# A change to a kernel

A Trainium2 kernel in raw Bass for eight cores. Each change is traced through the code before it is run; then its result is given, and at the end why.

## The inputs

From the reference program:

~~~python
D_MODEL = 1024
BATCH = 8
SEQ = 2048
DEPTH = 1
DEC_BATCH = 128
DEC_SEQ = 4
PAST_LEN = 16384
PAGE_SIZE = 128
N_META = 16
POOL_WINDOWS = (2, 4, 8, 16)
N_POOL_GROUPS = len(POOL_WINDOWS)
POOL_W = D_MODEL // 2
POOL_GC = POOL_W // N_POOL_GROUPS
POOL_BUF = max(POOL_WINDOWS) - 1
CONV_W = D_MODEL - POOL_W
CONV_HEADS = 4
CONV_K = 3
CONV_BUF = CONV_K - 1
MIX_W = POOL_W + CONV_W
IN_W = POOL_W + 3 * CONV_W
D_FF = 4 * D_MODEL
EPS = 1e-6
kernel_name = "hymba_pool_shortconv_decode_step"
def setup_inputs(seed: int = 0) -> dict:
    key = jax.random.key(seed)
    ks = jax.random.split(key, 16)
    f32 = jnp.float32
    n = lambda k, s, sc: jax.random.normal(k, s, f32) * sc
    return {
        "x_prompt": n(ks[0], (BATCH, SEQ, D_MODEL), 1.0),
        "x_sample": n(ks[1], (DEC_BATCH, DEC_SEQ, D_MODEL), 1.0),
        "state_pool": n(ks[2], (DEPTH, DEC_BATCH, POOL_BUF, POOL_W), 1.0),
        "state_conv": n(ks[3], (DEPTH, DEC_BATCH, CONV_BUF, CONV_W), 1.0),
        "meta_tokens": n(ks[4], (N_META, D_MODEL), 1.0),
        "norm1_g": 1.0 + n(ks[5], (DEPTH, D_MODEL), 0.05),
        "w_in": n(ks[6], (DEPTH, D_MODEL, IN_W), D_MODEL ** -0.5),
        "pool_w": n(ks[7], (DEPTH, N_POOL_GROUPS, POOL_GC, POOL_GC), POOL_GC ** -0.5),
        "pool_scale": 1.0 + n(ks[8], (DEPTH, POOL_W), 0.1),
        "conv_w": n(ks[9], (DEPTH, CONV_K, CONV_W), CONV_K ** -0.5),
        "w_out": n(ks[10], (DEPTH, MIX_W, D_MODEL), MIX_W ** -0.5),
        "norm2_g": 1.0 + n(ks[11], (DEPTH, D_MODEL), 0.05),
        "w1": n(ks[12], (DEPTH, D_MODEL, D_FF), D_MODEL ** -0.5),
        "w2": n(ks[13], (DEPTH, D_FF, D_MODEL), D_FF ** -0.5),
        "final_g": 1.0 + n(ks[14], (D_MODEL,), 0.05),
    }
~~~

## The kernel

This version passes the check below. Parts that the changes do not touch are left out, as marked.

~~~python
import contextlib
import numpy as np
import concourse.bass as bass
import concourse.mybir as mybir
from concourse.bass_utils import run_bass_kernel_spmd
F32 = mybir.dt.float32
BF16 = mybir.dt.bfloat16
U8 = mybir.dt.uint8
ALU = mybir.AluOpType
AF = mybir.ActivationFunctionType
N_CORES = 8
D = 1024
# ... lines 13 to 18 left out
POOL_WIN = (2, 4, 8, 16)
PROMPT_COLS = (448, 464, 464, 448, 224)
NG = len(PROMPT_COLS)
LAST = NG - 1
SKIP = tuple(NMETA if g == 0 else 0 for g in range(NG))
CSKIP = tuple(NMETA - 2 if g == 0 else 0 for g in range(NG))
SCOLS = tuple(NS if g == LAST else 0 for g in range(NG))
M_OUT = tuple(PROMPT_COLS[g] + SCOLS[g] for g in range(NG))
N_IN = tuple(SKIP[g] + M_OUT[g] for g in range(NG))
NB = max(N_IN)
H = 16
UL = H + max(PROMPT_COLS)
NBLK = 4
NSTEP = NBLK * NG
TM = M_OUT[LAST] // 2
# ... lines 34 to 36 left out
class Engine:
    def __init__(self, queue):
        self.queue = queue
        self.passed = {}
    def wait_ge(self, sem, count):
        if count > self.passed.get(id(sem), 0):
            self.queue.wait_ge(sem, count)
            self.passed[id(sem)] = count
def build_nc():
    nc = bass.Bass("TRN2", target_bir_lowering=False)
    def din(name, shape):
        return nc.dram_tensor(name, list(shape), F32, kind="ExternalInput").ap()
    def dout(name, shape):
        return nc.dram_tensor(name, list(shape), F32, kind="ExternalOutput").ap()
    xg = [din("x%d" % g, [4, 128, 2, N_IN[g]] if g < 2 else [128, 8, N_IN[g]]) for g in range(NG)]
# ... lines 52 to 54 left out
    win0_d = din("win0", [4, 128, 2, 4, 128])
# ... lines 56 to 79 left out
    X_OFF, X = [], []
# ... lines 81 to 95 left out
    ONES32 = carve(128 * 4, F32)
# ... lines 97 to 103 left out
    UB = carve(4 * UL * 4, F32, "p (c n) -> p c n", c=4)
# ... lines 105 to 118 left out
    SQ = [carve(2 * NB * 4, F32, "p (t n) -> p t n", t=2) for _ in range(2)]
    ACC = carve(2 * NB * 4, F32, "p (t n) -> p t n", t=2)
# ... lines 121 to 127 left out
    STG = [carve(4096, F32, "p (k n) -> p k n", k=2, at=o) for o in [X_OFF[2] + 4096 * j for j in range(3)] + [X_OFF[3] + 8192]]
    U1 = carve(4 * UL * 4, F32, "p (c n) -> p c n", c=4, at=X_OFF[3])
    assert 4 * NB * 4 <= 8 * N_IN[2] * 2 and 4 * UL * 4 <= 8192 <= 8 * N_IN[3] * 4 - 4096
    RSD = [[carve(NB * 4, F32, at=X_OFF[4] + (2 * g + j) * NB * 4) for j in range(2)] for g in range(2)]
# ... lines 132 to 145 left out
    SQ4 = (SQ[0], SQ[1], ACC, CV0)
    psall = nc.alloc_psum_tensor("psall", [128, 4096], F32).ap()
    PSP = [psall[:, i * 1024:(i + 1) * 1024].rearrange("p (t n) -> p t n", t=2) for i in range(4)]
    def ubuf(g):
        return U1 if g == 1 else UB
# ... lines 151 to 168 left out
    for kind, g, p in ROUND:
# ... lines 170 to 182 left out
    def pair(kind, g, p):
        return PLACE[kind, g, p]
# ... lines 185 to 190 left out
    def norm_src(v, k0, k1):
        return X[v][:, k0:k1, :] if v < 5 else xcols(v % 5, k0, k1)
    def norm_n(v):
        return N_IN[v] if v < 5 else M_OUT[v % 5]
# ... lines 195 to 203 left out
    def tail_pair(p):
        return PSP[(p + 1) % 2]
# ... lines 206 to 208 left out
    with contextlib.ExitStack() as st:
        def sem(name):
            return st.enter_context(nc.semaphore(name))
        cst_in, pwf_in, sp_in, sc_in = sem("cst_in"), sem("pwf_in"), sem("sp_in"), sem("sc_in")
        x_in = [[sem("x%d_%d_in" % (g, j)) for j in range(4)] if g < 2 else sem("x%d_in" % g) for g in range(NG)]
        win0_in = [sem("win0_%d_in" % j) for j in range(4)]
        win_in = [None] + [[sem("win%d_%d_in" % (q, c)) for c in range(4)] for q in range(1, 4)]
        wout_in = [sem("wout%d_in" % j) for j in range(2)]
        w1_in = [[sem("w1_%d_%d_in" % (i, h)) for h in range(2)] for i in range(2)]
        w2_in = [sem("w2_%d_in" % p) for p in range(4)]
        npp_out, nps_out, ncp_out, ncs_out, y_out = sem("npp_out"), sem("nps_out"), sem("ncp_out"), sem("ncs_out"), sem("y_out")
        ones_set, ones32_set, zero_set, psc_set = sem("ones_set"), sem("ones32_set"), sem("zero_set"), sem("psc_set")
        gained_v, gained_a, first_sq, first_sum = sem("gained_v"), sem("gained_a"), sem("first_sq"), sem("first_sum")
        cast_v, cast_a = sem("cast_v"), sem("cast_a")
# ... lines 223 to 228 stand in the diff
        u_halo, scan0_done, scan_done, ws_kept, pool0_done, pool_done, spool = (sem("u_halo"), sem("scan0_done"), sem("scan_done"), sem("ws_kept"),
                                                                                 sem("pool0_done"), sem("pool_done"), sem("spool"))
        tap = [sem("tap%d" % c) for c in range(4)]
        stap = [sem("stap%d" % c) for c in range(4)]
        z_halo = [sem("z_halo%d" % c) for c in range(4)]
        pws_set, wout_folded = sem("pws_set"), sem("wout_folded")
        sq_done, sum_chain, hi_done, ln_done, rs_done, applied = sem("sq_done"), sem("sum_chain"), sem("hi_done"), sem("ln_done"), sem("rs_done"), sem("applied")
        t_added, t_sq, t_sum, t_gain_a, t_gain_p, t_ln, t_rs, t_scaled = (sem("t_added"), sem("t_sq"), sem("t_sum"), sem("t_gain_a"), sem("t_gain_p"),
                                                                          sem("t_ln"), sem("t_rs"), sem("t_scaled"))
# ... lines 238 to 244 stand in the diff
                return z_done, 2 * g + p + 1
            if kind == "b":
                return y_done, 2 * g + p + 1
            if kind == "f":
                return relu_done, relus(g) + p + 1
            return {"o": x_mixed, "d": x_added}[kind], 4 * g + p + 1
        def hidden(i):
            on_v = sum(v <= i for v in SQUARE_V)
            if i // 4 in SEVEN:
                return squared_a, relus(i // 4 + 1) - on_v
            return (squared_v, on_v) if i in SQUARE_V else (squared_a, relus(i // 4) + i % 4 + 1 - on_v)
# ... lines 256 to 261 stand in the diff
            e.wait_ge(cast_v, 4)
            e.wait_ge(cast_a, 4)
            queue.dma_start(out=X[2], in_=xg[2]).then_inc(x_in[2], 16)
            e.wait_ge(pool0_done, 2)
            e.wait_ge(pool_done, 6)
            e.wait_ge(u_halo, 4)
            queue.dma_start(out=X[3], in_=xg[3]).then_inc(x_in[3], 16)
# ... lines 269 to 271 left out
            queue.dma_start(out=X[4], in_=xg[4]).then_inc(x_in[4], 16)
# ... lines 273 to 275 left out
            L = H + PROMPT_COLS[LAST]
            e.wait_ge(u_out_a, 6)
            queue.dma_start(out=npp, in_=UB[:, :, L - 15:L]).then_inc(npp_out, 16)
            e.wait_ge(us_out, 2)
# ... lines 280 to 292 left out
            for j in range(2):
                e.wait_ge(t_scaled, j + 1)
                queue.dma_start(out=yg[LAST][0, j], in_=OUT[0][:, 4 * j:4 * j + 4, :]).then_inc(y_out, 16)
            e.wait_ge(t_scaled, 3)
            queue.dma_start(out=yg[LAST][1, 0], in_=OUT[1][:, 0:4, :]).then_inc(y_out, 16)
# ... lines 298 to 303 left out
        def _(queue):
            e = Engine(queue)
            def claim(kind, g, p):
                for before in BEFORE[kind, g, p]:
# ... lines 308 to 311 left out
                if kind == "d" and g == FOURTH[0] and p == 2:
                    e.wait_ge(applied, 64)
                if kind != "s":
                    return PSP[PLACE[kind, g, p]]
            def warm(n):
                for _ in range(n):
                    queue.matmul(out=PSP[2][:, 1, 0:128], lhsT=ONES, rhs=ONES, start=True, stop=True)
# ... lines 319 to 333 stand in the diff
                    e.wait_ge(cast_a, j + 1)
                for c in range(4):
                    ps = claim("u", g, c // 2) if j == 0 and c % 2 == 0 else PSP[pair("u", g, c // 2)]
                    for k in (2 * j, 2 * j + 1):
                        gained(g, k)
                        ins = queue.matmul(out=ps[:, c % 2, 0:N_IN[g]], lhsT=WIN0K[:, k, c, :], rhs=H2[g][:, k, :], start=(k == 0), stop=(k == 7))
                    if j == 3 and c % 2 == 1:
                        ins.then_inc(u_full, 1)
            def stat(v):
# ... lines 343 to 348 left out
                queue.matmul(out=PSP[3][:, v % 2, 0:n], lhsT=ONES, rhs=HI[:, 0:n], start=True, stop=False)
                queue.matmul(out=PSP[3][:, v % 2, 0:n], lhsT=ONES, rhs=LO[:, 0:n], start=False, stop=True).then_inc(stat_full, 1)
            def fold(q):
                e.wait_ge(pws_set, q + 1)
                e.wait_ge(wout_in[0], 16)
                if q == 0:
                    e.wait_ge(rs_done, 4)
                else:
                    e.wait_ge(wout_folded, q)
# ... lines 358 to 364 stand in the diff
                ps = claim(kind, g, p)
                for t in range(2):
                    c = 2 * p + t
                    if q:
                        e.wait_ge(win_in[q][c], 16)
# ... lines 370 to 375 stand in the diff
                                           start=(k == 0), stop=(k == 7))
                    if t == 0 and fold_at is not None:
                        fold(fold_at)
                ins.then_inc(full, 1)
            def mixed_chunk(g, k):
                if k == 0:
                    e.wait_ge(pool0_done, g + 1)
                    if g == LAST:
                        e.wait_ge(spool, 1)
                elif k < 4:
                    e.wait_ge(pool_done, 3 * g + k)
                    if g == LAST:
# ... lines 388 to 395 left out
            def out_proj(g, p, stat_at=None):
# ... lines 397 to 400 left out
                for part in parts:
                    for t in range(2):
                        d = 2 * p + t
                        for k in part:
                            if stat_at is not None and stat_at[0:2] == (t, k):
                                stat(stat_at[2])
# ... lines 407 to 410 left out
            def up(i, p, stat_at=None):
# ... lines 412 to 456 left out
            def down(i, p, stat_at=None):
# ... lines 458 to 461 left out
                for t in range(2):
                    for f in range(8):
                        if stat_at is not None and stat_at[0:2] == (t, f):
                            stat(stat_at[2])
# ... lines 466 to 469 left out
            def tail_up(half, p):
                lo, h = half * TM, p // 2
                ps = claim("f", NSTEP - 1 + half, p)
                for t in range(2):
                    f = 2 * (p % 2) + t
                    for k in range(8):
                        ins = queue.matmul(out=ps[:, t, 0:TM], lhsT=W1H[1][h][:, k, f * 128:(f + 1) * 128], rhs=H2[LAST][:, k, lo:lo + TM],
# ... lines 477 to 492 left out
            def tail_stat(half):
                out = PSP[2][:, half, 0:TM]
                e.wait_ge(t_sum, (3, 4)[half])
                parts = (0, 2, 3) if half else (0,)
                for p in parts:
                    if p:
                        e.wait_ge(t_sq, 4 * half + p + 1)
                    for t in range(2):
# ... lines 501 to 520 stand in the diff
            in_proj("b", 0, 0, b_full)
            in_proj("c", 1, 1, c_full)
            in_proj("b", 0, 1, b_full)
            in_proj("h", 1, 0, h_full, fold_at=0)
            fold(1)
            in_proj("h", 1, 1, h_full, fold_at=2)
# ... lines 527 to 529 left out
            for p in range(2):
                in_proj("b", 1, p, b_full)
            out_proj(1, 0, stat_at=(0, 1, 2))
            out_proj(1, 1)
            out_proj(1, 2)
            out_proj(1, 3, stat_at=(1, 4, 3))
            in_proj("u", 2, 0, u_full)
            in_proj("u", 2, 1, u_full, stat_at=(1, 4, 4))
            for kind, full in (("c", c_full), ("h", h_full), ("b", b_full)):
                for p in range(2):
                    in_proj(kind, 2, p, full)
            for p in range(2):
                in_proj("u", 3, p, u_full)
            for p in range(2):
                in_proj("c", 3, p, c_full)
            in_proj("h", 3, 0, h_full)
            in_proj("h", 3, 1, h_full, stat_at=(0, 3, 5))
            for p in range(2):
                in_proj("b", 3, p, b_full)
            for p in range(4):
                out_proj(2, p)
            for p in range(2):
                in_proj("u", 4, p, u_full)
            in_proj("c", 4, 0, c_full, stat_at=(0, 5, 6))
            in_proj("c", 4, 1, c_full)
            for p in range(2):
                in_proj("h", 4, p, h_full)
            out_proj(3, 0)
            out_proj(3, 1, stat_at=(1, 6, 7))
# ... lines 559 to 597 left out
        def add_squares(e, queue, v, j):
# ... lines 599 to 603 left out
            queue.tensor_tensor(out=ACC[:, :, 0:n], in0=ACC[:, :, 0:n], in1=SQ[j % 2][:, :, 0:n], op=ALU.add).then_inc(sum_chain, 1)
        def fold_sum(e, queue, v):
            n = norm_n(v)
            e.wait_ge(sum_chain, chain(v) + 3)
            queue.tensor_tensor(out=ACC[:, 0, 0:n], in0=ACC[:, 0, 0:n], in1=ACC[:, 1, 0:n], op=ALU.add).then_inc(sum_chain, 1)
        def low_part(e, queue, v):
            n = norm_n(v)
            e.wait_ge(hi_done, v - 1)
            e.wait_ge(stat_full, v)
            queue.tensor_tensor(out=LO[:, 0:n], in0=ACC[:, 0, 0:n], in1=HI[:, 0:n], op=ALU.subtract).then_inc(sum_chain, 1)
        def conv_rms(e, queue, g, c):
# ... lines 615 to 617 left out
            e.wait_ge(rs_done, 2 * g + 1)
            queue.tensor_tensor(out=cv, in0=cv, in1=RSD[g][0][:, SKIP[g]:SKIP[g] + n], op=ALU.mult).then_inc(tap[c], 1)
        def pool0(e, queue, g):
            u, L = ubuf(g), H + PROMPT_COLS[g]
            u_there(e, g, 0)
            if g >= 2:
                e.wait_ge(o_full, 4 * (g - 2) + 4)
            queue.tensor_tensor(out=MD[g % 2][:, 0, 0:PROMPT_COLS[g]], in0=u[:, 0, H - 1:L - 1], in1=u[:, 0, H:L], op=ALU.subtract).then_inc(pool0_done, 1)
        def u_there(e, g, p):
            e.wait_ge(*(u_out_v, 2 * g + p + 1) if g < 2 else (u_out_a, 2 * (g - 2) + p + 1))
# ... lines 628 to 630 left out
        def spool_add(e, queue, c, level):
            L, Hh, step = 304, 240, 16 << level
            lo = Hh - (POOL_WIN[c] - 2) * 16 + 16 * sum(2 << i for i in range(level))
            src = UBS[:, c, :] if level == 0 else PT[(level - 1) % 2]
            e.wait_ge(us_out, c // 2 + 1)
# ... lines 636 to 639 left out
            queue.tensor_tensor(out=PT[level % 2][:, lo:L], in0=src[:, lo:L], in1=src[:, lo - step:L - step], op=ALU.add).then_inc(spool, 1)
# ... lines 641 to 643 left out
        def free_a2(e, i, p):
# ... lines 645 to 652 left out
            elif i == 1:
# ... lines 654 to 657 left out
        def _(queue):
            e = Engine(queue)
            def gain(g, k):
                e.wait_ge(cst_in, 16)
                e.wait_ge(x_in[g][k // 2], 16)
                queue.tensor_scalar(out=H2[g][:, k:k + 1, :], in0=X[g][:, k:k + 1, :], scalar1=g1T[:, k:k + 1], scalar2=None, op0=ALU.mult).then_inc(gained_v, 1)
            def halves(g, j, sq, after=0):
                n = N_IN[g]
                t = SQ4[j]
                e.wait_ge(first_sq, sq)
                e.wait_ge(first_sum, after)
                queue.tensor_tensor(out=t[:, 0, 0:n], in0=t[:, 0, 0:n], in1=t[:, 1, 0:n], op=ALU.add).then_inc(first_sum, 1)
            def add_square(j, sq, after):
                n = N_IN[1]
# ... lines 672 to 677 stand in the diff
            def scaled_out(g, p, dst, lo, hi, off, power, done):
                kind = "u" if done is u_out_v else "c"
                r = RSD[g][power - 1][:, lo:hi]
# ... lines 681 to 692 stand in the diff
                if g == 0:
                    scaled_out(0, p, ZB[:, 2 * p:2 * p + 2, CSKIP[0]:n], CSKIP[0], n, CSKIP[0], 2, c_out_v)
                else:
                    scaled_out(1, p, CT[:, 2 * p:2 * p + 2, 0:n], 0, n, 0, 2, c_out_v)
            def z_out(g, p):
                c0, lo, n = 2 * p, (0 if g == 0 else H) + CSKIP[g], PROMPT_COLS[g] + SKIP[g] - CSKIP[g]
                ps = PSP[pair("h", g, p)]
                z = ZB[:, c0:c0 + 2, lo:lo + n]
# ... lines 701 to 706 left out
                ins = queue.tensor_tensor(out=z, in0=ps[:, :, 0:n], in1=y, op=ALU.mult)
                if SCOLS[g]:
                    zs = ZBS[:, c0:c0 + 2, 32:96]
                    e.wait_ge(cs_out, p + 1)
                    ins = queue.tensor_tensor(out=zs, in0=ps[:, :, n:n + NS], in1=zs, op=ALU.mult)
                ins.then_inc(z_done, 1)
            def scan0(c):
                w, i = POOL_WIN[c], c - 1
                e.wait_ge(zero_set, 1)
                e.wait_ge(u_out_v, c // 2 + 1)
# ... lines 717 to 719 left out
                queue.tensor_tensor_scan(out=PT[i % 2][:, H - w:H], data0=UB[:, c, H - w:H], data1=ZERO[:, 0:w], initial=0.0,
                                         op0=ALU.add, op1=ALU.subtract).then_inc(scan0_done, 1)
            def scan(g, c):
                w, L, i = POOL_WIN[c], H + PROMPT_COLS[g], 3 * g + c - 1
                u = ubuf(g)[:, c, :]
                s = PT[i % 2]
                u_there(e, g, c // 2)
                if g == 0:
                    e.wait_ge(scan0_done, c)
                    first = s[:, H - 1:H]
                else:
                    e.wait_ge(ws_kept, i - 2)
                    if g < LAST or c == 1:
                        e.wait_ge(ws_kept, i - 1)
                    e.wait_ge(pool_done, i - 1)
                    first = WS[:, c:c + 1]
                if g == LAST and c > 1:
                    e.wait_ge(spool, SPOOL[c])
                queue.tensor_tensor_scan(out=s[:, H:L], data0=u[:, H:L], data1=u[:, H - w:L - w], initial=first, op0=ALU.add, op1=ALU.subtract).then_inc(scan_done, 1)
            def pool(g, c):
# ... lines 740 to 743 left out
                queue.scalar_tensor_tensor(out=MD[g % 2][:, c, 0:L - H], in0=ubuf(g)[:, c, H:L], scalar=-float(w), in1=PT[i % 2][:, H:L],
                                           op0=ALU.mult, op1=ALU.add).then_inc(pool_done, 1)
            def spool0():
                e.wait_ge(us_out, 1)
                e.wait_ge(sp_in, 16)
                e.wait_ge(o_full, 12)
                queue.tensor_tensor(out=MD[0][:, 0, PROMPT_COLS[LAST]:M_OUT[LAST]], in0=UBS[:, 0, 224:288], in1=UBS[:, 0, 240:304], op=ALU.subtract).then_inc(spool, 1)
            def spool_end(c):
                levels = c + 1
                e.wait_ge(spool, SPOOL[c] + levels + 1)
                queue.tensor_tensor(out=MD[0][:, c, PROMPT_COLS[LAST]:M_OUT[LAST]], in0=PT[(levels - 1) % 2][:, 240:304], in1=PT[levels % 2][:, 240:304],
                                    op=ALU.add).then_inc(spool, 1)
            def conv_tap(g, c, j):
# ... lines 757 to 759 left out
                queue.scalar_tensor_tensor(out=cv, in0=ZB[:, c, H - 2 + j:H - 2 + j + n], scalar=cw[:, j, c:c + 1], in1=cv, op0=ALU.mult, op1=ALU.add).then_inc(tap[c], 1)
            def conv_stap(c, j):
# ... lines 762 to 764 left out
                queue.scalar_tensor_tensor(out=cv, in0=ZBS[:, c, 16 * j:16 * j + NS], scalar=cw[:, j, c:c + 1], in1=cv, op0=ALU.mult, op1=ALU.add).then_inc(stap[c], 1)
            def y_out_pair(g, p):
                c0, n = 2 * p, M_OUT[g]
                e.wait_ge(b_full, 2 * g + p + 1)
                for c in (c0, c0 + 1):
                    e.wait_ge(tap[c], taps(g + 1))
                    if g == LAST:
                        e.wait_ge(stap[c], 3)
                if g >= 2:
                    e.wait_ge(o_full, 4 * (g - 2) + 4)
                queue.tensor_tensor(out=MD[g % 2][:, 4 + c0:6 + c0, 0:n], in0=PSP[pair("b", g, p)][:, :, 0:n], in1=cvbuf(g, p)[:, :, 0:n], op=ALU.mult).then_inc(y_done, 1)
            def add_mixed(g, p):
                x = xcols(g, 2 * p, 2 * p + 2)
                e.wait_ge(o_full, 4 * g + p + 1)
                queue.tensor_tensor(out=x, in0=PSP[pair("o", g, p)][:, :, 0:M_OUT[g]], in1=x, op=ALU.add).then_inc(x_mixed, 1)
            def add_mlp(i, p):
# ... lines 781 to 783 left out
                queue.tensor_tensor(out=x, in0=PSP[pair("d", i, p)][:, :, 0:M_OUT[g]], in1=x, op=ALU.add).then_inc(x_added, 1)
            def apply(v, k):
                g, n = v % 5, norm_n(v)
                e.wait_ge(rs_done, 4 + v - 1)
# ... lines 788 to 795 left out
                queue.scalar_tensor_tensor(out=norm_dst(v, k), in0=norm_src(v, k, k + 1), scalar=norm_gain(v)[:, k:k + 1],
                                           in1=PSP[3][:, v % 2, 0:n].unsqueeze(1), op0=ALU.mult, op1=ALU.mult).then_inc(applied, 1)
# ... lines 798 to 810 left out
            def sum_x(i, j):
# ... lines 812 to 816 left out
                e.wait_ge(stat_full, 10)
                e.wait_ge(m_full, 14 * seven(i))
                queue.tensor_tensor(out=XSUM[i >= 15][j][:, :, 0:h], in0=p, in1=q, op=op).then_inc(xs_summed, 1)
            def combine(i, u):
# ... lines 821 to 825 left out
                queue.tensor_tensor(out=c21, in0=G, in1=c21, op=ALU.add).then_inc(combined, 1)
# ... lines 827 to 829 left out
                queue.tensor_tensor(out=c22, in0=B, in1=c11, op=ALU.add).then_inc(combined, 1)
# ... lines 831 to 834 left out
                queue.tensor_tensor(out=c22, in0=G, in1=c22, op=ALU.add).then_inc(combined, 1)
                e.wait_ge(m_full, 7 * n + 7)
                queue.tensor_tensor(out=c11, in0=B, in1=c11, op=ALU.add).then_inc(combined, 1)
# ... lines 838 to 840 left out
            def square(i, p, m, lo, n):
# ... lines 842 to 844 left out
                queue.tensor_tensor(out=A2[m][:, 2 * p:2 * p + 2, lo:lo + n], in0=r, in1=r, op=ALU.mult).then_inc(squared_v, 1)
            def tail_add(half, p):
                i = 4 * half + p
                x = X[LAST][:, 2 * p:2 * p + 2, half * TM:half * TM + TM]
                e.wait_ge(t_full, i + 1)
                queue.tensor_tensor(out=x, in0=tail_pair(p)[:, :, 0:TM], in1=x, op=ALU.add).then_inc(t_added, 1)
            def tail_scale(half, j):
# ... lines 852 to 856 left out
                queue.tensor_tensor(out=y, in0=y, in1=PSP[2][:, half, 0:TM].unsqueeze(1).to_broadcast([128, 4, TM]), op=ALU.mult).then_inc(t_scaled, 1)
            queue.memset(ONES, 1.0 / D).then_inc(ones_set, 1)
            queue.memset(ONES32, 1.0 / D).then_inc(ones32_set, 1)
            queue.memset(ZERO, 0.0).then_inc(zero_set, 1)
            e.wait_ge(cst_in, 16)
            for c in range(4):
                queue.tensor_scalar(out=PSC[:, c:c + 1], in0=psc[:, c:c + 1], scalar1=1.0 / POOL_WIN[c], scalar2=None, op0=ALU.mult).then_inc(psc_set, 1)
            for j in range(4):
                gain(0, 2 * j)
                gain(0, 2 * j + 1)
                halves(0, j, j + 1)
            cast_win0(1)
            cast_win0(2)
# ... lines 870 to 892 stand in the diff
            c_out(0, 1)
            pool(0, 3)
            scan(1, 1)
            z_out(0, 0)
            pool(1, 1)
# ... lines 898 to 904 stand in the diff
            conv_tap(0, 3, 1)
            conv_tap(0, 1, 1)
            conv_tap(0, 2, 2)
            conv_tap(0, 1, 2)
            conv_tap(0, 3, 2)
# ... lines 910 to 917 stand in the diff
            conv_tap(1, 0, 2)
            conv_rms(e, queue, 1, 0)
            z_out(1, 1)
            conv_tap(1, 1, 1)
            conv_tap(1, 2, 1)
# ... lines 923 to 935 left out
            y_out_pair(1, 0)
            low_part(e, queue, 2)
            y_out_pair(1, 1)
# ... lines 939 to 951 left out
            scan(2, 1)
            pool0(e, queue, 2)
            pool(2, 1)
            scan(2, 2)
            scan(2, 3)
# ... lines 957 to 1197 left out
        def _(queue):
            e = Engine(queue)
            def gain(g, k):
                e.wait_ge(cst_in, 16)
                e.wait_ge(x_in[g][k // 2], 16)
                queue.activation(out=H2[g][:, k:k + 1, :], in_=X[g][:, k:k + 1, :], func=AF.Copy, scale=g1T[:, k:k + 1]).then_inc(gained_a, 1)
            def square_piece(g, j):
                e.wait_ge(x_in[g][j], 16)
                if g:
                    e.wait_ge(stat_full, 1)
                queue.activation(out=SQ4[j][:, :, 0:N_IN[g]], in_=X[g][:, 2 * j:2 * j + 2, :], func=AF.Square).then_inc(first_sq, 1)
            def cast_win0(k):
                e.wait_ge(win0_in[k // 2], 16)
                queue.copy(out=WIN0K[:, k].rearrange("p c e -> p (c e)"), in_=STG[k // 2][:, k % 2, :]).then_inc(cast_a, 1)
            def log_rms(v):
                n = norm_n(v)
                e.wait_ge(stat_full, v + 1)
                e.wait_ge(rs_done, 2 * v if v < 2 else v + 2)
                queue.activation(out=RS[:, 0:n], in_=PSP[3][:, v % 2, 0:n], func=AF.Ln, bias=EPS).then_inc(ln_done, 1)
            def rms(v):
                n = norm_n(v)
                e.wait_ge(ln_done, v + 2)
                queue.activation(out=PSP[3][:, v % 2, 0:n], in_=RS[:, 0:n], func=AF.Exp, scale=-0.5).then_inc(rs_done, 1)
            def first_rms(g, power):
                n = N_IN[g]
                e.wait_ge(ln_done, g + 2)
                queue.activation(out=RSD[g][power - 1][:, 0:n], in_=RS[:, 0:n], func=AF.Exp, scale=-0.5 * power).then_inc(rs_done, 1)
            def sq(v, j):
                g, n = v % 5, norm_n(v)
                if v < 5:
                    e.wait_ge(x_in[v], 16)
                elif v < 10:
# ... lines 1230 to 1232 left out
                if v == 2 and j < 3:
                    e.wait_ge(stat_full, 2)
                elif j == 3:
                    e.wait_ge(sum_chain, chain(v) + 1)
                else:
                    e.wait_ge(sum_chain, chain(v - 1) + (5, 3, 2)[j])
                queue.activation(out=(ACC if j == 0 else SQ[j % 2])[:, :, 0:n], in_=norm_src(v, 2 * j, 2 * j + 2), func=AF.Square).then_inc(sq_done, 1)
            def high(v):
                n = norm_n(v)
# ... lines 1242 to 1247 stand in the diff
                if g:
                    r = 0 if g == 1 else g
                    e.wait_ge(pool_done, 3 * r + 2 * p + 1)
                    if p == 0:
                        e.wait_ge(pool0_done, r + 1)
                queue.copy(out=ubuf(g + 1)[:, c0:c0 + 2, 0:H], in_=ubuf(g)[:, c0:c0 + 2, L - H:L]).then_inc(u_halo, 1)
            def keep_ws(g, c):
                L, i = H + PROMPT_COLS[g], 3 * g + c - 1
                e.wait_ge(scan_done, i + 1)
                queue.copy(out=WS[:, c:c + 1], in_=PT[i % 2][:, L - 1:L]).then_inc(ws_kept, 1)
            def tap0(g, c):
                p, n = c // 2, PROMPT_COLS[g]
                e.wait_ge(z_done, 2 * g + p + 1)
                if g == 0:
                    e.wait_ge(stat_full, 2)
                else:
                    e.wait_ge(z_halo[c], g)
                    e.wait_ge(y_done, 7 if g == LAST else 2 * (g - 1) + p + 1)
                queue.activation(out=cvbuf(g, p)[:, c % 2, 0:n], in_=ZB[:, c, H - 2:H - 2 + n], func=AF.Copy, scale=cw[:, 0, c:c + 1]).then_inc(tap[c], 1)
            def stap0(c):
                n = PROMPT_COLS[LAST]
# ... lines 1269 to 1271 left out
            def z_halo_copy(g, c):
                L = H + PROMPT_COLS[g]
                e.wait_ge(tap[c], taps(g) + 3)
                queue.copy(out=ZB[:, c, H - 2:H], in_=ZB[:, c, L - 2:L]).then_inc(z_halo[c], 1)
            def u_out(g, p):
                c0, n = 2 * p, PROMPT_COLS[g]
                ps = PSP[pair("u", g, p)]
                e.wait_ge(u_full, 2 * g + p + 1)
                r = 0 if g == 2 else g - 1
                e.wait_ge(pool_done, 3 * r + 2 * p + 1)
                if p == 0:
                    e.wait_ge(pool0_done, r + 1)
                e.wait_ge(u_halo, 2 * (g - 1) + p + 1)
                queue.copy(out=UB[:, c0:c0 + 2, H:H + n], in_=ps[:, :, 0:n]).then_inc(u_out_a, 1)
                if SCOLS[g]:
                    e.wait_ge(y_done, 8)
                    queue.copy(out=UBS[:, c0:c0 + 2, 240:304], in_=ps[:, :, n:n + NS]).then_inc(us_out, 1)
            def c_out(g, p):
                c0, n = 2 * p, PROMPT_COLS[g]
                ps = PSP[pair("c", g, p)]
                e.wait_ge(c_full, 2 * g + p + 1)
                e.wait_ge(z_halo[c0], g)
                e.wait_ge(z_halo[c0 + 1], g)
                queue.copy(out=ZB[:, c0:c0 + 2, H:H + n], in_=ps[:, :, 0:n]).then_inc(c_out_a, 1)
                if SCOLS[g]:
                    queue.copy(out=ZBS[:, c0:c0 + 2, 32:96], in_=ps[:, :, n:n + NS]).then_inc(cs_out, 1)
# ... lines 1298 to 1301 left out
            def fold_out(q):
                e.wait_ge(fold_full, q + 1)
                queue.copy(out=WOUT[:, q, :].rearrange("p (t n) -> p t n", t=2), in_=PSP[3]).then_inc(wout_folded, 1)
# ... lines 1305 to 1308 left out
            def relu(i, p, n):
# ... lines 1310 to 1314 left out
                queue.activation(out=RB[p % 2][:, :, 0:n], in_=PSP[pair("f", i, p)][:, :, 0:n], func=AF.Relu).then_inc(relu_done, 1)
            def square(i, p, m, lo, n):
                e.wait_ge(relu_done, relus(i) + p + 1)
                free_a2(e, i, p)
                queue.activation(out=A2[m][:, 2 * p:2 * p + 2, lo:lo + n], in_=RB[p % 2][:, :, 0:n], func=AF.Square).then_inc(squared_a, 1)
# ... lines 1320 to 1323 left out
            def take(i, u, j):
# ... lines 1325 to 1331 left out
                queue.copy(out=RT[(0, 2 + u)[j]][:, 0:m], in_=psall[:, 512 * (3 * u + 1 - j):512 * (3 * u + 1 - j) + m]).then_inc(m_out, 1)
# ... lines 1333 to 1364 left out
            def tail_square(half, p):
# ... lines 1366 to 1373 left out
                queue.activation(out=tail_squares(half, p), in_=X[LAST][:, 2 * p:2 * p + 2, half * TM:half * TM + TM], func=AF.Square).then_inc(t_sq, 1)
            def tail_gain(half, k):
                e.wait_ge(t_added, 4 * half + k // 2 + 1)
                queue.activation(out=OUT[half][:, k:k + 1, :], in_=X[LAST][:, k:k + 1, half * TM:half * TM + TM], func=AF.Copy, scale=fgT[:, k:k + 1]).then_inc(t_gain_a, 1)
            def tail_log(half):
                e.wait_ge(stat_full, 15 + half)
                e.wait_ge(*(t_rs, 1) if half else (rs_done, 16))
                queue.activation(out=RS[:, 0:TM], in_=PSP[2][:, half, 0:TM], func=AF.Ln, bias=EPS).then_inc(t_ln, 1)
            def tail_rms(half):
                e.wait_ge(t_ln, half + 1)
                queue.activation(out=PSP[2][:, half, 0:TM], in_=RS[:, 0:TM], func=AF.Exp, scale=-0.5).then_inc(t_rs, 1)
            queue.dma_start(out=CST, in_=cst_d).then_inc(cst_in, 16)
            e.wait_ge(ones32_set, 1)
            queue.activation(out=RS[:, 0:8], in_=ONES32[:, 0:8], func=AF.Ln, bias=EPS).then_inc(ln_done, 1)
            for j in range(4):
                square_piece(0, j)
# ... lines 1390 to 1400 stand in the diff
            gain(1, 3)
# ... lines 1402 to 1409 stand in the diff
            log_rms(1)
            first_rms(1, 1)
            first_rms(1, 2)
            keep_ws(0, 2)
            u_halo_copy(1, 0)
            keep_ws(0, 3)
            u_halo_copy(1, 1)
            keep_ws(1, 1)
            tap0(0, 0)
            for q in range(4):
                scale_pool_w(q)
# ... lines 1421 to 1432 stand in the diff
            fold_out(2)
            z_halo_copy(1, 0)
            fold_out(3)
            tap0(1, 1)
            tap0(1, 2)
# ... lines 1438 to 1460 left out
            u_out(2, 0)
# ... lines 1462 to 1464 left out
            u_out(2, 1)
            keep_ws(2, 1)
            u_halo_copy(2, 0)
            c_out(2, 0)
            keep_ws(2, 2)
            keep_ws(2, 3)
# ... lines 1471 to 1608 left out
            tail_square(1, 3)
            tail_log(1)
            tail_rms(1)
            e.wait_ge(t_scaled, 4)
            queue.dma_start(out=yg[LAST][1, 1], in_=OUT[1][:, 4:8, :]).then_inc(y_out, 16)
# ... lines 1614 to 1625 stand in the diff
            for j in range(2):
                queue.dma_start(out=WOUT[:, 4 * j:4 * j + 4, :], in_=wout_d[j]).then_inc(wout_in[j], 16)
            def load_w1(b, h):
                if b == 0:
                    e.wait_ge(*((u_full, 10), (c_full, 10))[h])
                elif b == 1:
# ... lines 1632 to 1635 left out
            def load_w2(b):
                for p in range(4):
                    if b == 0:
                        e.wait_ge(o_full, 20)
                    else:
                        e.wait_ge(d_full, 4 * (NG * (b - 1) + LAST) + p + 1)
                    queue.dma_start(out=W2B[:, p], in_=w2_d[b, p]).then_inc(w2_in[p], 16)
            def tail_sum(half, p):
                e.wait_ge(t_sq, 4 * half + p + 1)
                e.wait_ge(t_sum, 3 * half + p - 1)
                total = tail_squares(half, 0)
                queue.tensor_tensor(out=total, in0=total, in1=tail_squares(half, p), op=ALU.add).then_inc(t_sum, 1)
# ... lines 1648 to 1653 stand in the diff
            conv_rms(e, queue, 0, 3)
            conv_rms(e, queue, 1, 3)
            fold_sum(e, queue, 2)
            add_squares(e, queue, 3, 3)
            fold_sum(e, queue, 3)
# ... lines 1659 to 1748 left out
~~~

## The check

Each version is built for the chip and then run in the instruction-level simulator with its race detector on. The run must end, and the outputs must be finite and agree with the reference within bounds. A version can fail by a data race, a semaphore race, a deadlock, NaN or inf, wrong values, a read of memory that it has not written, or a refusal by the build. The simulator fills memory that was never written with NaN and refuses most reads of bytes that still belong to an earlier tile. The race detector takes semaphore waits and drains, with what follows from them, as order. Queue order serves between TensorE's matmuls and transposes, except in the row-tile case below; on another engine it does not order a compute instruction's write after an earlier compute instruction's read, whatever the distance. It also counts as data races, when nothing orders them, two engines on one PSUM bank and 32-partition quadrant, reads included; two matmuls from different row tiles of one tiling mode into one bank and quadrant; and two Pool instructions in which different Q7 cores both read or both write the same 16 partitions, the cores being counted from each operand's start partition. A wait on an engine's compute instruction covers its earlier compute instructions. Most reads of SBUF or PSUM bytes last written under another tensor's name are refused, padding included.

## Change 1, to the kernel above

~~~diff
--- before.py
+++ after.py
@@ -223,6 +223,7 @@
         u_full, c_full, h_full, b_full, o_full = sem("u_full"), sem("c_full"), sem("h_full"), sem("b_full"), sem("o_full")
         f_full, d_full, t_full, stat_full, fold_full = sem("f_full"), sem("d_full"), sem("t_full"), sem("stat_full"), sem("fold_full")
         u_out_v, u_out_a, us_out, c_out_v, c_out_a, cs_out = sem("u_out_v"), sem("u_out_a"), sem("us_out"), sem("c_out_v"), sem("c_out_a"), sem("cs_out")
+        u_taken = sem("u_taken")
         z_done, y_done, x_mixed, relu_done, x_added = sem("z_done"), sem("y_done"), sem("x_mixed"), sem("relu_done"), sem("x_added")
         squared_v, squared_a = sem("squared_v"), sem("squared_a")
         w_summed, xs_summed, m_full, m_out, combined = sem("w_summed"), sem("xs_summed"), sem("m_full"), sem("m_out"), sem("combined")
@@ -238,7 +239,7 @@
         block = st.enter_context(nc.Block())
         def emptied(kind, g, p):
             if kind == "u":
-                return (u_out_v, 2 * g + p + 1) if g < 2 else (u_out_a, 2 * (g - 2) + p + 1) if g < LAST else (us_out, p + 1)
+                return (u_out_v, p + 1) if g == 0 else (u_taken, p + 1) if g == 1 else (u_out_a, 2 * (g - 2) + p + 1) if g < LAST else (us_out, p + 1)
             if kind == "c":
                 return (c_out_v, 2 * g + p + 1) if g < 2 else (c_out_a, 2 * (g - 2) + p + 1) if g < LAST else (cs_out, p + 1)
             if kind == "h":
@@ -256,6 +257,12 @@
         @block.sync
         def _(queue):
             e = Engine(queue)
+            for j in range(4):
+                queue.dma_start(out=X[0][:, 2 * j:2 * j + 2, :], in_=xg[0][j]).then_inc(x_in[0][j], 16)
+            for j in range(4):
+                queue.dma_start(out=STG[j], in_=win0_d[j].rearrange("p k c e -> p k (c e)")).then_inc(win0_in[j], 16)
+            for j in range(4):
+                queue.dma_start(out=X[1][:, 2 * j:2 * j + 2, :], in_=xg[1][j]).then_inc(x_in[1][j], 16)
             e.wait_ge(win_in[1][0], 16)
             queue.dma_start(out=PWF, in_=pwt_d).then_inc(pwf_in, 16)
             e.wait_ge(wout_in[1], 16)
@@ -319,15 +326,18 @@
             def gained(g, k):
                 if g == 0:
                     e.wait_ge(gained_v, k + 1)
-                elif k in (1, 4, 6):
-                    e.wait_ge(gained_v, 9 + (1, 4, 6).index(k))
+                elif k in (1, 4, 6, 7):
+                    e.wait_ge(gained_v, 9 + (1, 4, 6, 7).index(k))
                 else:
-                    e.wait_ge(gained_a, 1 + (0, 2, 3, 5, 7).index(k))
+                    e.wait_ge(gained_a, 1 + (0, 2, 3, 5).index(k))
             def first_stat(j):
                 e.wait_ge(first_sum, j + 1)
                 ins = queue.matmul(out=PSP[3][:, 0, 0:N_IN[0]], lhsT=ONES32, rhs=SQ4[j][:, 0, 0:N_IN[0]], start=(j == 0), stop=(j == 3))
                 if j == 3:
                     ins.then_inc(stat_full, 1)
+            def second_stat():
+                e.wait_ge(first_sum, 9)
+                queue.matmul(out=PSP[3][:, 1, 0:N_IN[1]], lhsT=ONES32, rhs=SQ4[0][:, 0, 0:N_IN[1]], start=True, stop=True).then_inc(stat_full, 1)
             def u_step(g, j):
                 if g == 0:
                     e.wait_ge(cast_v, j + 1)
@@ -358,7 +368,7 @@
                 for t in range(2):
                     ins = queue.matmul(out=PSP[3][:, t, :], lhsT=PWS[:, q, :], rhs=WOUT[:, q, t * 512:(t + 1) * 512], start=True, stop=True)
                 ins.then_inc(fold_full, 1)
-            def in_proj(kind, g, p, full, fold_at=None, stat_at=None):
+            def in_proj(kind, g, p, full, fold_at=None, stat_at=None, sum_at=None):
                 q = "uchb".index(kind)
                 skip = {"u": 0, "c": CSKIP[g], "h": CSKIP[g], "b": SKIP[g]}[kind]
                 n = N_IN[g] - skip
@@ -370,6 +380,8 @@
                     for k in range(8):
                         if stat_at is not None and stat_at[0:2] == (t, k):
                             stat(stat_at[2])
+                        if sum_at == (t, k):
+                            second_stat()
                         if g >= 2:
                             e.wait_ge(applied, 8 * (g - 2) + k + 1)
                         ins = queue.matmul(out=ps[:, t, 0:n], lhsT=WIN0K[:, k, c, :] if q == 0 else WIN[q][:, c, k, :], rhs=H2[g][:, k, skip:],
@@ -501,20 +513,18 @@
                         ins = queue.matmul(out=out, lhsT=ONES32, rhs=tail_squares(half, p)[:, t, :], start=(p + t == 0), stop=(p == parts[-1] and t == 1))
                 ins.then_inc(stat_full, 1)
             e.wait_ge(ones_set, 1)
-            warm(60)
+            warm(90)
             e.wait_ge(ones32_set, 1)
             for j in range(4):
                 first_stat(j)
-                warm(8)
+                if j < 3:
+                    warm(8)
             for j in range(4):
                 u_step(0, j)
             for j in range(4):
                 u_step(1, j)
-            e.wait_ge(first_sum, 8)
-            queue.matmul(out=PSP[3][:, 1, 0:N_IN[1]], lhsT=ONES32, rhs=SQ4[0][:, 0, 0:N_IN[1]], start=True, stop=False)
-            queue.matmul(out=PSP[3][:, 1, 0:N_IN[1]], lhsT=ONES32, rhs=SQ4[3][:, 0, 0:N_IN[1]], start=False, stop=True).then_inc(stat_full, 1)
-            for p in range(2):
-                in_proj("c", 0, p, c_full)
+            in_proj("c", 0, 0, c_full)
+            in_proj("c", 0, 1, c_full, sum_at=(0, 4))
             for p in range(2):
                 in_proj("h", 0, p, h_full)
             in_proj("c", 1, 0, c_full)
@@ -672,6 +682,11 @@
                 e.wait_ge(first_sq, sq)
                 e.wait_ge(first_sum, after)
                 queue.tensor_tensor(out=SQ4[0][:, :, 0:n], in0=SQ4[0][:, :, 0:n], in1=SQ4[j][:, :, 0:n], op=ALU.add).then_inc(first_sum, 1)
+            def add_half(t, after):
+                n = N_IN[1]
+                e.wait_ge(first_sq, 8)
+                e.wait_ge(first_sum, after)
+                queue.tensor_tensor(out=SQ4[0][:, 0, 0:n], in0=SQ4[0][:, 0, 0:n], in1=SQ4[3][:, t, 0:n], op=ALU.add).then_inc(first_sum, 1)
             def cast_win0(k):
                 e.wait_ge(win0_in[k // 2], 16)
                 queue.tensor_copy(out=WIN0K[:, k].rearrange("p c e -> p (c e)"), in_=STG[k // 2][:, k % 2, :]).then_inc(cast_v, 1)
@@ -681,12 +696,16 @@
                 e.wait_ge(rs_done, 2 * g + power)
                 queue.tensor_tensor(out=dst, in0=PSP[pair(kind, g, p)][:, :, lo - off:hi - off], in1=r.unsqueeze(1).to_broadcast([128, 2, hi - lo]),
                                     op=ALU.mult).then_inc(done, 1)
-            def u_out(g, p):
-                lo, n = (0 if g == 0 else H), N_IN[g]
-                e.wait_ge(u_full, 2 * g + p + 1)
-                if g == 1:
-                    e.wait_ge(cast_a, 4)
-                scaled_out(g, p, ubuf(g)[:, 2 * p:2 * p + 2, lo:lo + n], 0, n, 0, 1, u_out_v)
+            def u_out(p):
+                n = N_IN[0]
+                e.wait_ge(u_full, p + 1)
+                scaled_out(0, p, UB[:, 2 * p:2 * p + 2, 0:n], 0, n, 0, 1, u_out_v)
+            def scale_u(p):
+                n = N_IN[1]
+                u = U1[:, 2 * p:2 * p + 2, H:H + n]
+                e.wait_ge(u_taken, p + 1)
+                e.wait_ge(rs_done, 3)
+                queue.tensor_tensor(out=u, in0=u, in1=RSD[1][0][:, 0:n].unsqueeze(1).to_broadcast([128, 2, n]), op=ALU.mult).then_inc(u_out_v, 1)
             def c_out(g, p):
                 n = N_IN[g]
                 e.wait_ge(c_full, 2 * g + p + 1)
@@ -870,23 +889,24 @@
             cast_win0(5)
             cast_win0(7)
             gain(1, 1)
-            u_out(0, 0)
-            u_out(0, 1)
+            u_out(0)
+            u_out(1)
             gain(1, 4)
             scan0(1)
             scan0(2)
+            gain(1, 6)
+            gain(1, 7)
             add_square(1, 6, 4)
-            gain(1, 6)
             add_square(2, 7, 5)
-            halves(1, 3, 8, 6)
-            halves(1, 0, 7, 7)
+            halves(1, 0, 7, 6)
+            add_half(0, 7)
+            add_half(1, 8)
             scan(0, 1)
-            pool0(e, queue, 0)
+            c_out(0, 0)
             pool(0, 1)
             scan(0, 2)
-            u_out(1, 0)
-            u_out(1, 1)
-            c_out(0, 0)
+            scale_u(0)
+            scale_u(1)
             scan0(3)
             pool(0, 2)
             scan(0, 3)
@@ -898,7 +918,6 @@
             scan(1, 2)
             z_out(0, 1)
             conv_tap(0, 0, 1)
-            scan(1, 3)
             conv_tap(0, 0, 2)
             c_out(1, 0)
             conv_tap(0, 2, 1)
@@ -910,8 +929,9 @@
             conv_rms(e, queue, 0, 1)
             c_out(1, 1)
             y_out_pair(0, 0)
+            y_out_pair(0, 1)
             pool(1, 2)
-            y_out_pair(0, 1)
+            scan(1, 3)
             pool(1, 3)
             z_out(1, 0)
             conv_tap(1, 0, 1)
@@ -1242,6 +1262,9 @@
                 e.wait_ge(sum_chain, chain(v) + 4)
                 e.wait_ge(stat_full, v)
                 queue.copy(out=HI[:, 0:n], in_=ACC[:, 0, 0:n]).then_inc(hi_done, 1)
+            def take_u(p):
+                e.wait_ge(u_full, 2 + p + 1)
+                queue.copy(out=U1[:, 2 * p:2 * p + 2, H:H + N_IN[1]], in_=PSP[pair("u", 1, p)][:, :, 0:N_IN[1]]).then_inc(u_taken, 1)
             def u_halo_copy(g, p):
                 c0, L = 2 * p, H + PROMPT_COLS[g]
                 e.wait_ge(*(u_out_v, 2 * g + p + 1) if g < 2 else (u_out_a, 2 * (g - 2) + p + 1))
@@ -1390,11 +1413,11 @@
             cast_win0(0)
             e.wait_ge(ln_done, 1)
             log_rms(0)
+            cast_win0(3)
             first_rms(0, 1)
-            cast_win0(3)
-            first_rms(0, 2)
             cast_win0(4)
             cast_win0(6)
+            first_rms(0, 2)
             gain(1, 0)
             square_piece(1, 0)
             gain(1, 2)
@@ -1402,8 +1425,9 @@
             square_piece(1, 1)
             gain(1, 5)
             square_piece(1, 2)
-            gain(1, 7)
             square_piece(1, 3)
+            take_u(0)
+            take_u(1)
             u_halo_copy(0, 0)
             u_halo_copy(0, 1)
             keep_ws(0, 1)
@@ -1421,12 +1445,12 @@
             keep_ws(1, 2)
             tap0(0, 2)
             tap0(0, 3)
-            keep_ws(1, 3)
             z_halo_copy(0, 0)
             tap0(0, 1)
             z_halo_copy(0, 2)
             z_halo_copy(0, 1)
             z_halo_copy(0, 3)
+            keep_ws(1, 3)
             fold_out(0)
             fold_out(1)
             tap0(1, 0)
@@ -1614,12 +1638,7 @@
         @block.gpsimd
         def _(queue):
             e = Engine(queue)
-            for j in range(4):
-                queue.dma_start(out=X[0][:, 2 * j:2 * j + 2, :], in_=xg[0][j]).then_inc(x_in[0][j], 16)
-            for j in range(4):
-                queue.dma_start(out=STG[j], in_=win0_d[j].rearrange("p k c e -> p k (c e)")).then_inc(win0_in[j], 16)
-            for j in range(4):
-                queue.dma_start(out=X[1][:, 2 * j:2 * j + 2, :], in_=xg[1][j]).then_inc(x_in[1][j], 16)
+            e.wait_ge(x_in[1][0], 16)
             for q in range(1, 4):
                 for c in range(4):
                     queue.dma_start(out=WIN[q][:, c:c + 1], in_=win_d[q - 1, c:c + 1].rearrange("c p k e -> p c k e")).then_inc(win_in[q][c], 16)
@@ -1648,6 +1667,7 @@
             def tail_gain(k):
                 e.wait_ge(t_added, 4 + k // 2 + 1)
                 queue.tensor_scalar(out=OUT[1][:, k:k + 1, :], in0=X[LAST][:, k:k + 1, TM:2 * TM], scalar1=fgT[:, k:k + 1], scalar2=None, op0=ALU.mult).then_inc(t_gain_p, 1)
+            pool0(e, queue, 0)
             pool0(e, queue, 1)
             conv_rms(e, queue, 0, 0)
             conv_rms(e, queue, 0, 2)
~~~

### Trace

1. The hunks in order.
- New semaphore `u_taken`. `emptied("u",1,p)` now names `(u_taken, p+1)`.
- The sync queue takes over the loads of X[0], STG and X[1] from gpsimd.
- `gained` for group 1: k in (1,4,6,7) on `gained_v`, (0,2,3,5) on `gained_a`.
- `second_stat` is one matmul behind `first_sum >= 9`, placed inside `in_proj("c",0,1)` at (0,4).
- `warm` counts change.
- Vector: `add_half`, `u_out(p)`, `scale_u(p)`, new order; `pool0(0)` leaves; `scan(1,3)` moves later.
- Scalar: `take_u` writes U1 from PSUM; `gain(1,7)` goes; `first_rms(0,2)` and `keep_ws(1,3)` move.
- gpsimd: waits `x_in[1][0]`, then loads weights; runs `pool0(0)`.

2. Gain counts. Vector does gain(0,0..7), so `gained_v` is 8, then gain(1,1)=9, gain(1,4)=10, gain(1,6)=11, gain(1,7)=12. The index in (1,4,6,7) gives 9, 10, 11, 12. Scalar does 0, 2, (3 in the unprinted-between line `gain(1,3)`), 5, giving 1..4. Both match.

3. The `first_sum` chain. halves(0,j) gives 1..4. Then add_square(1,6,4)=5, add_square(2,7,5)=6, halves(1,0,7,6)=7, add_half(0,7)=8, add_half(1,8)=9. `first_sq` counts: group 0 gives 4, group 1 gives 5..8 for j=0..3. halves(1,0) needs 7 (j=0..2 squared), and add_half needs 8 (j=3). add_half adds SQ4[3][:,0] and [:,1] into SQ4[0][:,0], so the sum is complete: pieces 0+1+2 folded over t, plus both halves of piece 3. `second_stat` waits 9. The value matches the old two-matmul sum.

4. Is SQ4 reuse ordered? Scalar's square_piece(1,j) waits `stat_full >= 1`, after first_stat(3), so earlier readers are done. After second_stat, later overwrites: sq(2,j) waits `stat_full` 2, and tap0(0) waits 2 before writing CV0, which is SQ4[3]. add_half reads SQ4[3] before 9, and second_stat follows 9. Closed by `e.wait_ge(stat_full, 2)`.

5. PSUM of second_stat: PSP[3][:,1], a bank of its own within PSP[3] (512 fp32). Only one matmul, start and stop. Who else uses PSP[3] then? log_rms(0) reads PSP[3][:,0], another bank. `fold` writes PSP[3] later, behind `rs_done >= 4`; rs_done increments come from first_rms(0,1),(0,2),(1,1),(1,2), so 4 arrives after log_rms(1) has read bank 1. Fine.

6. `rs_done` order. first_rms(0,1)=1, first_rms(0,2)=2, first_rms(1,1)=3, (1,2)=4. u_out(p) waits 0+1=1 and reads RSD[0][0]. c_out(0) waits 2. scale_u waits 3 and reads RSD[1][0]. log_rms(1) waits `rs_done` 2 before overwriting RS; first_rms(0,2) reads RS and counts 2. first_rms(0) waits ln_done 2: the priming Ln is 1, log_rms(0) is 2. Consistent.

7. RSD memory: `at=X_OFF[4]`, with X[4] loaded much later. Moving first_rms changes nothing there. U1 sits at X_OFF[3], of size 4*UL*4 with UL = 16+464 = 480, or 7680 bytes. STG[3] is at X_OFF[3]+8192, so U1 does not touch it; STG[0..2] lie at X_OFF[2]. The assert bounds U1 at 8192 and X[3] less 4096. So does dropping `e.wait_ge(cast_a, 4)` in the old u_out matter? Old code waited it for g==1 only. U1's bytes overlap only what lies at X_OFF[3]..+7680. X[2] occupies 8*N_IN[2]*4 = 8*464*4 = 14848 bytes; STG[0..2] cover 12288 from X_OFF[2]. If X_OFF[3] is X_OFF[2]+14848 or elsewhere, no overlap appears. Further, take_u waits `u_full >= 3`, incremented by u_step(1,3), which follows on the tensor queue the u_step(0,3) waits `cast_a` 4 and `cast_v` 4. So the order holds through `e.wait_ge(cast_a, j + 1)` in any case.

8. u_full and PSUM of u(1). u_step(g,3) increments at c=1 and c=3: group 0 gives 1, 2; group 1 gives 3, 4. take_u(p) waits 3+p. It reads PSP[pair("u",1,p)][:, :, 0:464] and writes U1[..., 16:480], n=N_IN[1]=464: shapes match, and `copy` from PSUM on ScalarE is legal. The PSUM release now is `u_taken`, p+1. The claim loop waits `emptied` of the earlier occupants; a vector reader no longer reads that PSUM. Closed.

9. scale_u on Vector: in-place on U1, both inputs in SBUF, fp32, waits `u_taken` and `rs_done` 3. Increments `u_out_v`: u_out(0)=1, u_out(1)=2, scale_u(0)=3, scale_u(1)=4, since Vector alone increments it. Consumers use 2*g+p+1 for g<2: `u_there(1,p)` waits 3, 4.

10. The halo question: u_halo_copy(0,p) on scalar writes U1[..,0:16] from UB after `u_out_v` 1, 2. It is disjoint from the columns 16:480 that scale_u writes. pool0(1) reads u[:,0,H-1:L-1], so it needs the halo: the unseen wait in `u_there` lines is left out (lines 628 to 630), but the function is unchanged. Then u_halo_copy(1,p) reads U1's tail after `u_out_v` 3, 4; it waits the scaled value. Good.

11. u_halo_copy(1,p) writes UB[..,0:16] after waiting r=0 counts: `pool_done` 2p+1 and `pool0_done >= 1`. pool0(0) now runs on Pool and reads UB chunk 0 with H-1:L-1. `pool0_done` is incremented by Pool in order 0 then 1, so both increments come from one engine. Is the count 1 certain to mean pool0(0)? Pool finishes instructions in queue order per core, and a completed instruction needs all eight cores; pool0(0) precedes. The increment of 2 by pool0(1) follows. Could pool0(1)'s increment come before pool0(0)'s? Each core takes its share in order, so the last core finishes 0 first. No. pool0 (g>=2) stays on Vector: pool0(2) increments to 3, while Pool gave 1 and 2. A two-engine counter existed already: Vector's 0, Pool's 1, Vector's 2. What matters for a wait of 2 is that Vector's third comes after Pool's second: pool0(2) follows `u_there(2,0)`, u_out_a, whose u_out(2,0) waits r=0: `pool0_done` 1. For Pool0(1)'s ordering before pool0(2), o_full 4 (`e.wait_ge(o_full, 4*(g-2)+4)`) brings group 0's mixed_chunk(0,0), which itself waits only `pool0_done` 1. Does Vector's pool0(2) follow pool0(1)? u(2) matmuls need H2[2], whose apply follows stat 2, and out_proj(1,...) precedes in the tensor queue: mixed_chunk(1,0) waits `pool0_done` 2, and u_full for group 2 comes after out_proj(1). So it is ordered via u_full.

12. But mixed_chunk(0,0) waiting 1: both increments now come from Pool, so 1 is pool0(0). X[3]'s load waits `pool0_done` 2, pool_done 6, `u_halo` 4: U1 readers scan/pool(1,c), pool0(1) and halo copies are covered, and scale_u precedes them.

13. pool0(0) on Pool: operands `MD[0][:,0]`, UB; tensor_tensor subtract in SBUF, as pool0(1) already does. u_there(0,0) waits `u_out_v` 1. It reads column H-1=15; UB columns 0..15 for group 0 are meta tokens, lo=0, n=N_IN[0]=464: written by u_out. SKIP 16+448=464 fits.

14. Weight loads: Pool waits `x_in[1][0] >= 16` before DMAs; this comes from the sync queue, whose first DMAs have no waits. sync later waits `win_in[1][0]`, after X[1] is issued. No cycle. Pool's first compute, pool0(0), is after the load issues; load_w1(0,h) waits u_full 10 but the printed call places are unseen in the gap; these definitions precede and pool0(1) followed them before, so ordering is unchanged.

15. Scans and PT. PT[i%2], i=3g+c-1: scan(0,1) i=0, scan(0,2) i=1, scan(0,3) i=2, scan(1,1) i=3, scan(1,2) i=4, scan(1,3) i=5. scan(1,3) waits `ws_kept` i-2=3, i-1=4, `pool_done` 4 (i-1). pool_done 4 is pool(1,1). Order on Vector is scan(1,2), ..., pool(1,2), scan(1,3), pool(1,3): pool_done 5 before it. `ws_kept` 4 is keep_ws(1,1), `ws_kept` 5 is keep_ws(1,2). keep_ws(1,3) is the sixth.

16. Deadlock check on the moves. keep_ws(1,3) now sits on scalar after z_halo_copy(0,0..3) and before fold_out(0). It waits scan_done 6, scan(1,3), which Vector issues after c_out(1,1), y_out_pair(0,0) and (0,1), pool(1,2). 
- y_out_pair(0,1) needs `b_full` 2, tap[2], tap[3] of group 0, with conv_rms on Pool for 0 and 3.
- c_out(1,1) needs z_halo? In its printed g=1 form it writes CT and waits `c_full` 4, `rs_done` 4.
- Tensor order: c00, c01, h00, h01, c(1,0), b(0,0), c(1,1), b(0,1), h(1,0) with fold(0), fold(1), h(1,1) with fold(2).
b(0,1) precedes fold(0), so `b_full` 2 needs no fold_out. fold(1) waits `wout_folded` 1, after keep_ws(1,3) on scalar; that needs y_out_pair(0,1), hence b(0,1), already before. But does b(0,1) claim a PSUM pair whose release lies later? PLACE is unseen. h(1,0) may claim a pair released by y_out_pair or c_out(1): those precede scan(1,3) on Vector.

17. Vector's need before scan(1,3): z_out(0,1), conv taps, tap0(0,c) on scalar, all before keep_ws(1,3) there; conv_rms(0,0), (0,2) on Pool, (0,1) on Vector, (0,3) on Pool. Pool order: pool0(0), pool0(1), conv_rms(0,0), (0,2), (0,3). pool0(1) needs u_out_v 3 and halo. No loop. z_halo_copy(0,c) waits tap counts taps(0)+3, met by conv taps before c_out(1,1). z_out(1,0) follows pool(1,3) on Vector and writes ZB needing z_halo; scalar has issued those.

18. Earlier cycle: c_out(0,0) on Vector is placed after scan(0,1), needing `rs_done` 2 and `c_full` 1. in_proj c(0,0) is before second_stat, which sits in c(0,1). c(0,1) claims a pair; if it reuses u(0,*) or u(1,*), release is u_out (before) or `u_taken` (scalar, after square_piece(1,3), which needs only stat_full 1 and x_in). second_stat needs `first_sum` 9, before scan(0,1) on Vector, which needs gain(1,6) and squares. scale_u needs rs_done 3, thus stat_full 2, thus c(0,1) at (0,4). If c(0,1) reused the pair of c(0,0), c_out(0,0) precedes scale_u on Vector. In that case the move of c_out(0,0) ahead of scale_u rules that cycle out. pool(0,1) needs only `scan_done` 1, and scan(0,2) only `u_out_v` 2 and scan0.

19. pool(0,1), i=0, and scan(0,2): scan(0,2) waits scan0_done 2; `pool_done` wait is i-1=0. scan0(3) reuses PT[0] and its waits are in unprinted lines 717 to 719. Relative to the earlier code, scan0(3) still follows pool(0,1). keep_ws(0,1) is on scalar after take_u and u_halo_copy(0,p), and before log_rms(1); scale_u waits log_rms(1). If scan0(3) waits `ws_kept` 1 that is earlier on scalar. keep_ws(0,1) waits scan_done 1, and scan(0,1) precedes scale_u. Sound.

20. scalar's u_halo_copy(0,p) waits u_out_v 1, 2: u_out precedes on Vector, and for g=0 no pool wait. Sits after take_u, which needs u_step(1): gains 6 and 7 on Vector precede add_square, with `u_out` before. The four pairs minus PSP[3] are three: with three pairs for u0 (two) and u1 (two), u(1,1) may reuse u(0,0), freed by u_out(0), whose rs_done 1 precedes on scalar. gain(1,1) ahead of u_out needs only x_in. No loop. warm's PSP[2][:,1] writes run on TensorE order before the claims.

21. Weighing: nothing found fails. The riskiest new access is scale_u rewriting U1 in place after scalar's take_u, closed by `e.wait_ge(u_taken, p + 1)`, with later readers behind `u_out_v` 3 and 4. PLACE and BEFORE are unseen, so a hidden cycle through a claim, or an unprinted wait relying on pool0(0) being on Vector, stays possible. The forecast is that it passes.

Verdict before the run: it passes the check (chance of passing: 77 in 100).

### Result

The version passed the check. It also gave the right result on a Trainium2 chip.

## Why change 1 passed

A near version deadlocked:

~~~text
DeadlockException: Deadlock detected!
simulate(): machine quiescent with 5 timeline(s) still parked — deadlock:
  Core 0: ACT waits for DVE, DVE waits for ACT.
  Core 0: ACT is stuck at I-6931 (EventSemaphore, just before kernel.py:1280): scan_done (Sem187) is 5 and must be >= 6. DVE I-5477 (TensorScalarPtr, kernel.py:757) would add 1, but comes 24 instructions after I-5453, where DVE is stuck; 9 more instructions would add to it.
  Core 0: DVE is stuck at I-5453 (EventSemaphore, just before kernel.py:779): tap1 (Sem193) is 0 and must be >= 1. ACT I-6935 (Activation, kernel.py:1289) would add 1, but comes 4 instructions after I-6931, where ACT is stuck; 16 more instructions would add to it.
[cut]
~~~

From that version to this one:

~~~diff
--- before.py
+++ after.py
@@ -1446,5 +1446,4 @@
             tap0(0, 2)
             tap0(0, 3)
-            keep_ws(1, 3)
             z_halo_copy(0, 0)
             tap0(0, 1)
@@ -1452,4 +1451,5 @@
             z_halo_copy(0, 1)
             z_halo_copy(0, 3)
+            keep_ws(1, 3)
             fold_out(0)
             fold_out(1)
~~~

The place most easily broken is the handover of the carried pool sum. On Vector the change puts `scan(1, 3)` after the group 0 taps, `c_out(1, 1)`, both `y_out_pair(0, ...)` and `pool(1, 2)`. On Scalar `keep_ws(1, 3)` waits `scan_done >= i + 1`, with i = 5, so 6, and the sixth count on Vector's queue is `scan(1, 3)`'s. It must therefore stand after every Scalar instruction that Vector needs before that scan. `tap0(0, 1)` is one: it gives tap[1] its first count, for which `conv_tap(0, 1, 1)` waits.

In this version `keep_ws(1, 3)` follows `z_halo_copy(0, 3)`, so `tap0(0, 1)` is already issued. The near version put it before `z_halo_copy(0, 0)` and `tap0(0, 1)`. Its message shows the cycle: ACT at I-6931 has scan_done 5 and needs 6; DVE at I-5453 has tap1 0 and needs 1. The missing scan, I-5477, comes 24 instructions after the stuck DVE, and the missing tap, I-6935, comes 4 after the stuck ACT. The rule comes from the code and the message: each queue stops at an unmet wait, so nothing behind it can supply the other side.

The trace in hindsight. Steps 16 and 17 decided it: step 17 placed "tap0(0,c) on scalar, all before keep_ws(1,3)", which is the relation that the near version broke.

Four side facts are false. Step 4, "sq(2,j) waits `stat_full` 2": that holds for j < 3; j = 3 waits `sum_chain`. Step 14, "load_w1(0,h) waits u_full 10": h = 1 waits `c_full` 10. Step 16, under y_out_pair(0,1), "conv_rms on Pool for 0 and 3": that pair uses chunks 2 and 3, and `conv_rms` of both is on Pool, as step 17 lists. Step 19, "`pool_done` wait is i-1=0": for g = 0 `scan` waits through `u_there` and on `scan0_done`, with no `pool_done` wait. None changes the outcome.

Steps 16, 18 and 20 rested on unprinted `PLACE` and `BEFORE`, and step 19 on unprinted waits in `scan0`; the pass settles those doubts about deadlock for the checker, and the chip's result was right.

To carry over. When an instruction that raises a semaphore moves later on one engine, list what it now stands behind there, and check that the other engine issues everything those need before its own wait on that semaphore.
